# A change to a kernel

A Trainium2 kernel in Tile. Each change is traced through the code before it is run; then its result is given, and at the end why.

## The inputs

From the reference program:

~~~python
D_MODEL = 1024
BATCH = 1
SEQ = 256
DEPTH = 1
N_MEM = 256
D_FF = 2816
NORM_EPS = 1e-6
NEG_INF = -1e30
FORCE_SCORE = 1e4
NSA_HEADS = 8
NSA_GROUPS = 2
NSA_HPG = NSA_HEADS // NSA_GROUPS
NSA_HEAD_DIM = 64
CMP_BLOCK = 32
CMP_STRIDE = 16
CMP_HIDDEN = 256
SEL_BLOCK = 64
SEL_TOPK = 16
WINDOW = 512
WIN_QBLOCK = 128
SEL_QCHUNK = 16
REL_BUCKETS = 32
REL_MAX_DIST = 128
DN_HEADS = 4
DN_HEAD_DIM = 128
DN_CONV = 4
DN_CHUNK = 64
X_HEADS = 4
X_HEAD_DIM = 128
N_BRANCH = 3
NSA_Q = NSA_HEADS * NSA_HEAD_DIM
NSA_KV = NSA_GROUPS * NSA_HEAD_DIM
DN_W = DN_HEADS * DN_HEAD_DIM
X_W = X_HEADS * X_HEAD_DIM
IN_SPLITS = (NSA_Q, 6 * NSA_KV, 3 * NSA_HEADS, 3 * DN_W, DN_HEADS, DN_HEADS, DN_W, X_W)
IN_WIDTH = NSA_Q + 6 * NSA_KV + 3 * NSA_HEADS + 3 * DN_W + 2 * DN_HEADS + DN_W + X_W
DEPTH_2 = 2
D_CONV = D_MODEL // 2
D_POOL = D_MODEL // 2
CONV_K = 31
POOL_WINDOWS = (2, 4, 8, 16)
N_POOL_GROUPS = len(POOL_WINDOWS)
POOL_GROUP = D_POOL // N_POOL_GROUPS
N_BRANCHES = 2
def setup_inputs(seed=0):
    out = dict(first_inputs(seed))
    for name, value in second_inputs(seed + 1).items():
        if name != "x":
            out[name + "_2"] = value
    return out
def setup_inputs(seed=0):
    import zlib
    import numpy as np
    out = dict(_drawn_inputs(seed))
    spreads = {}
    factors = {'ffn1_pre_norm': 2.872,
     'ffn1_post_norm': 4.124,
     'cmp_pos_k': 8.0,
     'dn_out_norm': 3.703,
     'mem_norm': 8.0,
     'mix_post_norm': 4.019,
     'ffn2_pre_norm': 4.852,
     'ffn2_post_norm': 6.469,
     'mixer_norm_g_2': 5.493,
     'b_ada_2': 3.068,
     'conv_b_2': 8.0,
     'conv_ln_g_2': 8.0,
     'conv_ln_b_2': 8.0,
     'b_conv_out_2': 8.0,
     'pool_scale_2': 3.626,
     'ffn_norm_g_2': 3.329,
     'b_router_group_2': 8.0,
     'b_router_expert_2': 8.0}
    for name, (base, spread) in spreads.items():
        noise = np.random.default_rng([zlib.crc32(name.encode()), seed]).standard_normal(out[name].shape)
        drawn = base * np.exp(spread * noise) if base else spread * noise
        out[name] = jnp.asarray(drawn.astype(out[name].dtype))
    for name, factor in factors.items():
        out[name] = (out[name] * factor).astype(out[name].dtype)
    return out
~~~

## The kernel

This version passes the check below. Parts that the changes do not touch are left out, as marked.

~~~python
import ml_dtypes
import numpy as np
from collections import deque
from contextlib import ExitStack
import concourse.bass as bass
import concourse.bacc as bacc
import concourse.tile as tile
from concourse import mybir
from concourse.bass_utils import run_bass_kernel_spmd
F32 = mybir.dt.float32
F32R = mybir.dt.float32r
BF16 = mybir.dt.bfloat16
# ... lines 13 to 15 left out
PSUM = bass.MemoryType.PSUM
T = 256
KD = 8
EPS = 1e-6
def fm(v):
    return np.ascontiguousarray(np.asarray(v).reshape(-1, 128).T)
def blocks(w, order):
# ... lines 23 to 26 left out
    ns = [o[1] for o in order]
    b = w4[ks, ns]
# ... lines 29 to 33 left out
class Packer:
# ... lines 35 to 38 left out
    def add(self, name, arr):
        arr = np.asarray(arr)
        arr = arr.reshape(arr.shape[0], -1)
        if arr.shape[0] < 128:
            arr = np.concatenate([arr, np.zeros((128 - arr.shape[0], arr.shape[1]), np.float32)], 0)
        self.off[name] = (self.width, arr.shape[1])
        self.parts.append(arr)
        self.width += arr.shape[1]
    def array(self):
        return np.ascontiguousarray(np.concatenate(self.parts, 1).astype(np.float32, copy=False))
def pack_ffn(w_gate, w_up, w_down):
    wg = np.asarray(w_gate)
    both = np.concatenate([wg, np.asarray(w_up)], 1)
# ... lines 52 to 56 left out
def bucket(dist):
    exact = 16
    d = np.maximum(dist, 1).astype(np.float32)
    lb = exact + (np.log(d / np.float32(exact)) / np.float32(np.log(128 / exact)) * np.float32(16)).astype(np.int32)
    return np.where(dist < exact, dist, np.minimum(lb, 31))
def const_arrays(base, mix, mixt, mixb):
    base.add("ident", np.eye(128))
    base.add("ones", np.ones((128, 128)))
    base.add("eps", np.full((128, 1), EPS))
    i = np.arange(128)
    same = (i[:, None] // 64) == (i[None, :] // 64)
    mix.add("Amask", ((i[:, None] <= i[None, :]) & same) * 1.0)
    mix.add("Bmask", ((i[:, None] > i[None, :]) & same) * 1.0)
    r, c = i[:, None] % 64, np.arange(64)[None, :]
    mixb.add("identc", (r == c) * 1.0)
    mixb.add("upperc", (r <= c) * 1.0)
# ... lines 73 to 76 left out
    dist = np.arange(384) - 127
    oh = np.zeros((128, 384), np.float32)
    bk = bucket(np.maximum(dist, 0))
    for m in range(384):
        if dist[m] < 0:
            oh[32, m] = 1.0
        else:
            oh[bk[m], m] = 1.0
    mixt.add("onehot", oh)
# ... lines 86 to 94 stand in the diff
MR = 8
YL = 1
LA = 5
MV = 3
TB = 4
NH2 = 10
SB = 2
STB = 1
EX = 11
# ... lines 104 to 121 left out
def pack(inp):
    I = {n: np.asarray(v) for n, v in inp.items()}
    g = {n: Packer() for n in ("base", "pre", "mix", "mixt", "mixb", "l2", "l2b")}
    base, mix = g["base"], g["mix"]
# ... lines 126 to 129 left out
    const_arrays(base, mix, g["mixt"], g["mixb"])
# ... lines 131 to 138 left out
    for base_c in (dn + 512, dn, dn + 1024):
        cols.append(np.arange(base_c, base_c + 512))
    for i in (0, 1, 2, 4):
        cols.append(np.arange(512 + i * 128, 512 + i * 128 + 128))
    for c in range(4):
        cols += [np.arange(c * 64, c * 64 + 64), np.arange((4 + c) * 64, (4 + c) * 64 + 64)]
    cols.append(np.arange(3360, 3872))
    cols.append(np.arange(2848, 3360))
# ... lines 147 to 149 left out
    tk = np.concatenate([np.arange(512 + 3 * 128, 512 + 4 * 128), np.arange(512 + 5 * 128, 512 + 6 * 128),
                         np.arange(1280, 1304), np.arange(2840, 2848)])
    wt = w[:, tk]
# ... lines 153 to 157 left out
    for n in ("nsa", "dn", "mem"):
        wb = I["w_branch_" + n][0]
        if n == "nsa":
            perm = np.concatenate([np.concatenate([np.arange(c * 64, c * 64 + 64), np.arange((4 + c) * 64, (4 + c) * 64 + 64)]) for c in range(4)])
# ... lines 162 to 164 left out
    for n in ("k", "v"):
        w1 = I[f"cmp_{n}_w1"][0]
        d["cw1" + n] = np.ascontiguousarray(w1.reshape(2, 8, 128, 256).transpose(0, 2, 1, 3).reshape(2, 128, 2048))
        w2 = I[f"cmp_{n}_w2"][0].reshape(2, 128, 64).transpose(1, 0, 2)
        if n == "k":
            w2 = np.concatenate([w2, w2], 2)
        mix.add("cw2" + n, w2)
        pos = I["cmp_pos_" + n][0].reshape(16, 2, 64)
        mix.add("pos" + n, pos.transpose(1, 2, 0).reshape(128, 16))
    g["pre"].add("rel", np.concatenate([I["rel_bias"], np.full((1, 8), -1e30, np.float32)], 0))
# ... lines 175 to 192 left out
    for l in range(2):
# ... lines 194 to 209 left out
        pw = q("pool_w").reshape(4, 128, 2, 128).transpose(1, 0, 2, 3)
# ... lines 211 to 218 left out
class Split:
# ... lines 220 to 222 left out
    def __getitem__(self, i):
        if self.parts[i] is None:
# ... lines 225 to 227 left out
            src = self.raw[:, i * hw:(i + 1) * hw]
# ... lines 229 to 239 left out
class Sums:
# ... lines 241 to 245 left out
    def square(self, x):
        sq = self.b.wk.tile([128, T], F32, name="sq", tag=self.b.sq[0], bufs=self.b.sq[1])
        self.b.nc.scalar.activation(sq, x, AF.Square)
        return sq
    def add(self, x):
        self.put(self.square(x))
    def put(self, sq):
        b = self.b
        self.last = b.nc.tensor.matmul(self.ss, lhsT=b.C("ones"), rhs=sq, start=self.i == 0, stop=self.i == self.n - 1)
# ... lines 255 to 271 left out
    def add(self, h):
        b, k = self.b, self.k
        nc = b.nc
        g = b.S(self.gain, k)
        p, q = (self.acc if k == 0 else (b.t1([128, T], "crp"), b.t1([128, T], "crq")))
        nc.scalar.activation(q, h, AF.Square, scale=g)
        nc.vector.scalar_tensor_tensor(p, h, g, self.x[:, k, :], ALU.mult, ALU.mult)
        if k:
            nc.gpsimd.tensor_tensor(self.acc[0], self.acc[0], p, ALU.add)
            nc.vector.tensor_tensor(self.acc[1], self.acc[1], q, ALU.add)
        self.k += 1
    def finish(self):
        self.ps = [self.b.psw([128, T], f"crs{i}") for i in range(2)]
        for i in range(2):
            self.last = self.b.nc.tensor.matmul(self.ps[i], lhsT=self.b.C("ones"), rhs=self.acc[i], start=True, stop=True)
# ... lines 287 to 299 left out
class Body:
    def __init__(self, tc, a, off, es, ring=4, hl=3):
# ... lines 302 to 304 left out
        self.cp = es.enter_context(tc.tile_pool(name="const", bufs=1))
# ... lines 306 to 311 left out
        self.dram = es.enter_context(tc.tile_pool(name="dram", bufs=1, space=bass.MemoryType.DRAM))
        self.tiles = {}
# ... lines 314 to 327 left out
    def phase(self, name, es, n1=6, nw=4, sq=("sq", 2)):
        self.sq = sq
        self.wk = es.enter_context(self.tc.tile_pool(name=name, bufs=2, reuse_waits="tile"))
        self.ps = es.enter_context(self.tc.tile_pool(name=name + "ps", bufs=1, space=PSUM, reuse_waits="tile"))
        self.n1 = n1
        self.nw = nw
    def C(self, name, i=None, n=1):
        t = self.tiles[name]
        return t if i is None else t[:, i:i + n]
# ... lines 337 to 369 left out
    def mm3t(self, out, w, k, n, x, tt, start, stop):
# ... lines 371 to 373 left out
        tk = slice(tt * 128, tt * 128 + 128)
# ... lines 375 to 380 left out
        return self.ps.tile(shape, dt, name=name, tag="w", bufs=self.nw)
# ... lines 382 to 389 left out
        nc.scalar.activation(s, ss_ps, AF.Sqrt, bias=self.C(eps), scale=1.0 / n)
# ... lines 391 to 428 left out
    def half(self, name):
# ... lines 430 to 450 left out
    def ffn_body(self, x, name, u, r, steps, side, mid=None, gap=None, sx=None):
# ... lines 452 to 477 left out
        for j in range(NH):
# ... lines 479 to 488 left out
            sg = self.t1([128, T], "sg")
# ... lines 490 to 524 left out
    def rel_bias(self):
        nc = self.nc
        pr = self.psw([8, 384], "prel")
        oh = self.load(self.a["c_mixt"], 384)
        nc.tensor.matmul(pr, lhsT=self.C("rel")[0:33, :], rhs=oh[0:33, 0:384], start=True, stop=True)
        relr = self.wk.tile([128, 512], F32, name="relr", tag="gr", bufs=2)[0:8, 0:384]
        nc.vector.tensor_copy(relr, pr)
        self.bias = self.dram.tile([8, 384], F32, name="reld")
# ... lines 533 to 540 left out
    def mem_norm(self):
# ... lines 542 to 546 left out
        for k in range(KD):
            u = self.t1([128, T], "u")
# ... lines 549 to 551 left out
    def mem_k(self):
# ... lines 553 to 555 left out
        for sl in range(2):
            w = self.wslot(a["memk"][sl])
            for i in range(2):
                ps = self.psw([128, T], name="mk")
                self.dense(w, i * KD, self.memn, ps)
                nc.scalar.copy(self.mK[:, sl * 2 + i, :], ps)
    def mem_v(self):
        nc, a = self.nc, self.a
        ps = [self.psw([128, 512], name="mv") for _ in range(2)]
# ... lines 565 to 571 left out
        for tt in range(2):
            nc.scalar.copy(self.mV[:, tt, :], ps[tt])
        yield
    def pc(self, shape, name, dt=F32):
        return self.ps.tile(shape, dt, name=name, tag="c", bufs=3)
    def e1(self, shape, name, dt=F32):
        return self.wk.tile(shape, dt, name=name, tag="e1", bufs=3)
    def c4(self, name):
        return self.pc([128, 4, 64], name)
    def h2(self, name):
        return self.wk.tile([128, 4, 64], F32, name=name, tag="h2", bufs=NH2)
    def pn(self, shape, name, dt=F32):
        return self.ps.tile(shape, dt, name=name, tag="n", bufs=2)
# ... lines 585 to 588 left out
    def t4(self, shape, name, dt=F32):
        return self.wk.tile(shape, dt, name=name, tag="t4", bufs=self.n4)
    def t2(self, shape, name, dt=F32):
        return self.wk.tile(shape, dt, name=name, tag="t2", bufs=self.n2)
    def t1(self, shape, name, dt=F32):
        return self.wk.tile(shape, dt, name=name, tag="t1", bufs=self.n1)
    def tr(self, out, in_, ident=None):
        n = in_.shape[0]
        return self.nc.tensor.transpose(out, in_, self.C("ident")[0:n, 0:n])
    def mixer(self, x, r, steps, dbg=None):
        with ExitStack() as es:
            self.phase("mixer", es, nw=3, sq=("g1", 2))
            self.load_consts("mix", self.wk)
            self.load_consts("mixb", self.wk)
            self.n4, self.n2, self.n1 = 8, 6, 3
            self.mixer_body(x, r, steps, dbg)
    def mixer_body(self, x, r, steps, dbg):
        nc, a, C = self.nc, self.a, self.C
# ... lines 607 to 609 left out
        def small(shape, name):
            return wk.tile(shape, F32, name=name, bufs=1)
        ws = [self.split(self.load(a["wtok"][s], 1152), 1152) for s in range(2)]
        V = small([128, 2, 256], "V")
        gab = small([128, 2, 32], "gab")
        ps = [self.psw([128, 288], name="tok") for _ in range(2)]
        for k in range(KD):
            for tt in range(2):
                self.mm3t(ps[tt], ws[k // 4][(k % 4) // 2], (k, k % 2), 288, u, tt, k == 0, k == KD - 1)
        for tt in range(2):
            nc.vector.tensor_copy(gab[:, tt, :], ps[tt][:, 256:288])
            nc.scalar.copy(V[:, tt, :], ps[tt][:, 0:256])
        th = small([128, 2, 28], "th")
        nc.scalar.activation(th[:, :, 0:24], gab[:, :, 0:24], AF.Tanh, scale=0.5)
# ... lines 624 to 630 stand in the diff
        nc.vector.scalar_tensor_tensor(na, z, -1.0, z, ALU.mult, ALU.min)
        ex = small([128, 2, 4], "ex")
        exd = nc.scalar.activation(ex, na, AF.Exp)
        ea = small([128, 4], "ea")
        with self.tc.issue_after(exd.ins):
            nc.scalar.activation(ea, C("alog"), AF.Exp)
        den = small([128, 2, 4], "den")
        nc.vector.tensor_scalar(den, ex, 2.0, None, ALU.add)
        nc.vector.reciprocal(den, den)
        sv = small([128, 2, 4], "sv")
        nc.vector.tensor_tensor(sv, ex, den, ALU.mult)
        s2 = small([128, 2, 4], "s2")
        nc.vector.tensor_tensor(s2, sv, sv, ALU.mult)
        hp = small([128, 2, 4], "hp")
        nc.vector.tensor_scalar(hp, s2, 1.0 / 17, 1.0 / 15, ALU.mult, ALU.add)
        for d in (13, 11, 9, 7, 5, 3, 1):
# ... lines 647 to 653 stand in the diff
        Tb = [self.m4([128, 4, 256], "Tb") for _ in range(2)]
        dap = self.bias[:, :]
        win = a["win"]
        wslots = {}
        def wchunk(ci, name):
            sl = ci // 2
            if sl not in wslots:
                wslots[sl] = self.wslot(win[sl])
            ps = self.psw([128, T], name=name)
# ... lines 663 to 670 stand in the diff
            nc.scalar.activation(y, ps, AF.Copy, scale=C("dnw", ci * 4 + 3))
            for i in (1, 2, 3):
                nc.vector.scalar_tensor_tensor(y[:, i:], ps[:, 0:T - i], C("dnw", ci * 4 + 3 - i), y[:, i:], ALU.mult, ALU.add)
            t = self.t1([128, T], "yt")
            turned = nc.scalar.activation(t, y, AF.Tanh, scale=0.5)
            if ci == TB:
# ... lines 677 to 777 stand in the diff
            X[tt] = self.h2("X")
            nc.vector.transpose(X[tt].rearrange("p h i -> p (h i)"), XT[tt].rearrange("p h i -> p (h i)"))
            XB[tt] = self.t2([128, 4, 128], "XB")
# ... lines 781 to 789 stand in the diff
                Y = self.h2("Y")
                nc.vector.tensor_tensor(Y, prod("py", MT[tt], X[tt]), bc(f"lvl{s}"), ALU.mult)
                if s < 32:
                    nc.vector.tensor_tensor(X[tt], X[tt], prod("px", XT[tt], Y), ALU.subtract)
# ... lines 794 to 843 stand in the diff
        for vi, n in enumerate("kv"):
            F = self.m2([128, 16, 32], "F")
            nc.gpsimd.memset(F[:, :, 30:32], 0.0)
            own = wchunk(12 + vi, "cmp")
            raw = self.e1([128, T], "raw2")
            nc.scalar.copy(raw, own)
            other = self.pn([128, T], "turn")
            nc.tensor.matmul(other[0:64], lhsT=C("ident")[64:128, 64:128], rhs=raw[64:128], start=True, stop=True)
            nc.tensor.matmul(other[64:128], lhsT=C("ident")[0:64, 0:64], rhs=raw[0:64], start=True, stop=True)
            for ps, flip in ((own, 0), (other, 1)):
                for par in range(2):
                    g = par ^ flip
                    pr_ = slice(par * 64, par * 64 + 64)
                    for hf in range(2):
                        src = ps[pr_, hf * 16:hf * 16 + 240].rearrange("p (c j r) -> p j c r", c=15, j=8, r=2)[:, :, :, par]
                        pos = C("pos" + n)[pr_, hf * 8:hf * 8 + 8].unsqueeze(2).to_broadcast([64, 8, 15])
                        nc.vector.tensor_tensor(F[pr_, hf * 8:hf * 8 + 8, g * 15:g * 15 + 15], src, pos, ALU.add)
# ... lines 861 to 868 left out
            nc.scalar.copy(part, pp)
# ... lines 870 to 873 left out
            nc.scalar.activation(tt_, ph, AF.Tanh, scale=0.5)
# ... lines 875 to 877 left out
            for kk in range(2):
                self.tr(pT[:, kk, :], hid[:, kk * 128:kk * 128 + 128])
            hT = self.e1([128, 2, 30], "hT")
            nc.vector.tensor_scalar(hT, pT, 0.5, None, ALU.mult)
            if n == "k":
                pk = self.pn([128, 30], "pkc")
                for kk in range(2):
                    nc.tensor.matmul(pk, lhsT=C("cw2k")[:, kk * 128:kk * 128 + 128], rhs=hT[:, kk, :], start=kk == 0, stop=kk == 1)
                nc.vector.tensor_copy(kcz[0:64, 0, :], pk[0:64, 0:15])
                nc.vector.tensor_copy(kcz[64:128, 1, :], pk[64:128, 15:30])
            else:
                pv = self.pn([15, 2, 64], "pvc")
                for g in range(2):
                    for kk in range(2):
                        nc.tensor.matmul(pv[:, g, :], lhsT=hT[:, kk, g * 15:g * 15 + 15], rhs=C("cw2v")[:, kk * 64:kk * 64 + 64],
                                         start=kk == 0, stop=kk == 1)
                nc.vector.tensor_copy(vc, pv)
        kz = self.m4([128, 2, 2, T], "kz")
        nc.gpsimd.memset(kz, 0.0)
        for br_ in range(2):
            ps = wchunk(14 + br_, "ksw")
            nc.scalar.copy(kz[0:64, br_, 0, :], ps[0:64, :])
            nc.scalar.copy(kz[64:128, br_, 1, :], ps[64:128, :])
# ... lines 901 to 906 left out
        for tt in range(2):
# ... lines 908 to 910 left out
        for tt in range(2):
# ... lines 912 to 915 left out
            mx = small([128, 4, 2], f"cmx{tt}")
            nc.vector.tensor_reduce(mx, lg, AX.X, ALU.max)
            nc.vector.tensor_tensor(lg, lg, mx.unsqueeze(3).to_broadcast([128, 4, 2, nb]), ALU.subtract)
            nc.scalar.activation(lg, lg, AF.Exp)
            sm = small([128, 4, 2], f"csm{tt}")
            nc.vector.tensor_reduce(sm, lg, AX.X, ALU.add)
            nc.vector.reciprocal(sm, sm)
            nc.vector.tensor_tensor(sm, sm, sg[:, tt, 0:8].rearrange("p (a c) -> p c a", a=2), ALU.mult)
# ... lines 924 to 927 left out
        for c in range(4):
            po = self.pn([128, T], "po")
            for tt in range(2):
# ... lines 931 to 933 left out
                if tt == 0:
# ... lines 935 to 938 left out
                    for g in range(2):
                        nc.vector.tensor_tensor(Pv[0][:, :, g, :], pl[0][:, :, g, :],
                                                Tb[g][:, c:c + 1, 127::-1].to_broadcast([128, 2, 128]), ALU.add)
                else:
                    pl, Pg = [], []
                    for b_ in range(2):
# ... lines 945 to 948 left out
                        Pg.append([P2[b_][:, g, :] for g in range(2)])
# ... lines 950 to 956 left out
                for b_, g in grp:
                    nc.scalar.activation(Pg[b_][g], Pg[b_][g], AF.Exp, bias=mx[:, b_, g:g + 1], accum_out=sm[:, b_, g:g + 1])
                nc.vector.reciprocal(sm, sm)
                nc.vector.tensor_tensor(sm, sm, sg[:, tt, 8:24].rearrange("p (b a c) -> p b a c", b=2, a=2)[:, :, :, c], ALU.mult)
# ... lines 961 to 965 left out
                for kt in range(nkt):
                    pT = self.pn([128, 2, 2, 128], "pT")
                    for b_, g in grp:
                        self.tr(pT[:, b_, g, :], Pg[b_][g][:, kt * 128:kt * 128 + 128])
                    t = self.m2([128, 2, 2, 128], "PT")
                    (nc.scalar.copy if kt else nc.vector.tensor_copy)(t, pT)
                    PT.append(t)
                pcT = self.pn([15, 2, 128], "pcT")
                for g in range(2):
                    self.tr(pcT[0:nb, g, :], Pc[:, tt, c, g, 0:nb])
                PcT = self.e1([15, 2, 128], "PcT")
                nc.scalar.copy(PcT[0:nb], pcT[0:nb])
# ... lines 978 to 986 left out
        if dbg:
            dbg("oN", nh.bitcast(F32))
            dbg("oD", dnh.bitcast(F32))
        mh, ml = self.m4([128, 4, T], "mh", F32R), self.m4([128, 4, T], "ml", F32R)
        for h in range(4):
            ps = wchunk(20 + h, "mq")
            qm = self.wk.tile([128, T], F32, name="qm", tag="qm", bufs=3)
            nc.scalar.copy(qm, ps)
# ... lines 995 to 1002 left out
            for tt in range(2):
                nc.scalar.activation(P[:, tt, :], pl[:, tt, :], AF.Exp, bias=mx[:, tt:tt + 1], scale=DN_SCALE, accum_out=sm[:, tt:tt + 1])
# ... lines 1005 to 1008 left out
            for kt in range(2):
                for tt in range(2):
                    self.tr(pT[:, kt, tt * 128:tt * 128 + 128], P[:, tt, kt * 128:kt * 128 + 128])
            PT = self.m2([128, 2, 256], "PTm")
            nc.vector.tensor_copy(PT, pT)
            po = self.pn([128, T], "pom")
            for kt in range(2):
                nc.tensor.matmul(po, lhsT=self.mV[:, kt, h * 128:h * 128 + 128], rhs=PT[:, kt, :], start=kt == 0, stop=kt == 1)
            self.xsplit(po, mh[:, h, :], ml[:, h, :])
# ... lines 1018 to 1032 stand in the diff
            nc.scalar.activation(t, ps, AF.Tanh, scale=0.5)
            nc.vector.scalar_tensor_tensor(z4[:, h, :], t, 1.0, ps, ALU.add, ALU.mult)
# ... lines 1035 to 1048 stand in the diff
            G = [self.wk.tile([128, 4, T], F32, name="G", tag="G", bufs=4) for _ in range(2)]
            for c2 in range(4):
                w = self.wslot(a["wbg"][bi * 4 + c2])
                for i in range(2):
                    ps = self.psw([128, T], name="bg")
                    self.dense(w, i * KD, u, ps)
                    nc.scalar.activation(G[c2 // 2][:, (c2 % 2) * 2 + i, :], ps, AF.Tanh, scale=0.5)
            return G
        def branch(n, G, xs):
            for sl in range(2):
                wb = self.wslot(a["wb_" + n][sl])
                for i in range(4):
                    ps = self.psw([128, T], name="br")
# ... lines 1062 to 1073 left out
        for sl, i, t in branch("dn", G1, (dnh, dnl)):
            nc.vector.tensor_tensor(t, t, G0[sl][:, i, :], ALU.add)
            mg.append(t)
        mgh = [self.t4([128, 4, T], "mgh", F32R) for _ in range(2)]
        mgl = [self.t4([128, 4, T], "mgl", F32R) for _ in range(2)]
        for ci in range(KD):
            h_, l_ = mgh[ci // 4][:, ci % 4, :], mgl[ci // 4][:, ci % 4, :]
            nc.scalar.mul(h_, mg[ci], 0.5)
            nc.vector.scalar_tensor_tensor(l_, mg[ci], 0.5, h_.bitcast(F32), ALU.mult, ALU.subtract)
# ... lines 1083 to 1085 left out
        for sl in range(4):
            w = self.wslot(a["wout"][sl])
            ps = (self.pc if sl < 2 else self.pn)([128, 2, T], "ho")
            for i in range(2):
                for k in range(KD):
                    self.mm3(ps[:, i, :], w, i * KD + k, (mgh[k // 4], mgl[k // 4]), k % 4, k == 0, k == KD - 1)
                hs.append(ps[:, i, :])
# ... lines 1093 to 1099 left out
    def ada(self, l):
        nc, a, C = self.nc, self.a, self.C
# ... lines 1102 to 1104 left out
        for r in range(3):
            acc = self.wk.tile([128, 2048], F32, name="adaacc", tag="adaacc", bufs=1)
            for k in range(KD):
                w = self.load(a[f"ada{l}"][r * KD + k])
                for h in range(2):
                    c = slice(h * 1024, h * 1024 + 1024)
# ... lines 1111 to 1117 left out
            for b in range(4):
                nc.tensor.matmul(ps[b * 32:b * 32 + 32], lhsT=C("ones")[:, 0:32], rhs=acc[:, b * 512:b * 512 + 512], start=True, stop=True)
            row = self.wk.tile([128, 512], F32, name="row", tag="row", bufs=1)
            nc.scalar.copy(row, ps)
            pt = self.psw([128, 4, 128], "adat")
            for j in range(4):
                self.tr(pt[:, j, :], row[:, j * 128:j * 128 + 128])
            nc.vector.tensor_copy(mod[:, r * 16:r * 16 + 16].rearrange("p (b j) -> p j b", j=4), pt[:, :, 0:128:32])
# ... lines 1126 to 1139 left out
    def mixer2(self, x, l, r, dbg=None):
        with ExitStack() as es:
            self.soon = es.enter_context(self.tc.tile_pool(name=f"l{l}early", bufs=2, reuse_waits="tile"))
# ... lines 1143 to 1148 left out
        return self.ps.tile(shape, F32, name=name, tag="x4", bufs=4)
    def mixer2_body(self, x, l, r, dbg):
        nc, a, C, wk = self.nc, self.a, self.C, self.wk
# ... lines 1152 to 1159 left out
        def chunk(ci, name, alloc=self.psw):
# ... lines 1161 to 1189 left out
        for c in range(4):
            pg = chunk(2 * c, "cg")
# ... lines 1192 to 1201 left out
                nc.tensor.matmul(mu, lhsT=C("ones"), rhs=acc[:, c, :], start=c == 0, stop=c == 3)
        def spread():
            ss = self.psw([128, T], "vss")
            for c in range(4):
                nc.vector.scalar_tensor_tensor(acc[:, c, :], mu, -1.0 / 512, acc[:, c, :], ALU.mult, ALU.add)
                sq = wk.tile([128, T], F32, name="sq", tag="sq", bufs=2)
                nc.scalar.activation(sq, acc[:, c, :], AF.Square)
                nc.tensor.matmul(ss, lhsT=C("ones"), rhs=sq, start=c == 0, stop=c == 3)
            return ss
        for ci in range(16):
# ... lines 1212 to 1231 left out
        def norm():
# ... lines 1233 to 1237 left out
            for c in range(4):
# ... lines 1239 to 1241 left out
                cl.parts.append(self.soon.tile([128, T], F32R, name="cl", tag="cacc", bufs=4))
# ... lines 1243 to 1247 left out
        ln = norm()
# ... lines 1249 to 1279 left out
        for j, ci in enumerate(order):
# ... lines 1281 to 1307 left out
        def route(n):
            for tt in range(2):
                tk = slice(tt * 128, tt * 128 + 128)
                turned = self.tr(xt[tt][n // 4][:, n % 4, :], x[:, n, tk])
            for tt in range(2):
                tk = slice(tt * 128, tt * 128 + 128)
# ... lines 1314 to 1330 left out
        nc, C = self.nc, self.C
        self.wra = C("wr")
        ps = self.psw([128, 36], "crow")
# ... lines 1334 to 1337 left out
        nc.vector.tensor_tensor(self.crow, ps, C("br"), ALU.add)
        w = self.wra.rearrange("p (k n) -> p k n", n=36)
        nc.vector.tensor_tensor(w, w, C(f"modA{l}", 8, 8).unsqueeze(2).to_broadcast([128, KD, 36]), ALU.mult)
    def router(self, rp, xt, s4, l):
        nc, C = self.nc, self.C
# ... lines 1343 to 1352 left out
        nc.scalar.activation(r, r, AF.Sqrt, bias=C("eps"), scale=1.0 / 1024)
        nc.vector.reciprocal(r, r)
        lg = sm([128, 2, 36])
        for tt in range(2):
# ... lines 1357 to 1363 left out
        gl = lg[:, :, 0:4]
        el = lg[:, :, 4:36].rearrange("p t (g j) -> p t g j", g=4)
        def first(v, m, n):
# ... lines 1367 to 1370 left out
            t, t2, o = sw(sh), sm(sh[:-1]), sm(sh)
# ... lines 1372 to 1379 left out
        def groups():
# ... lines 1381 to 1385 left out
            dg, eg, pg = sm([128, 2, 4]), sm([128, 2, 4]), sm([128, 2])
# ... lines 1387 to 1410 left out
        ohg, eg, pg = done["g"]
# ... lines 1412 to 1415 left out
        pk = self.psw([128, 2, 32], "rank")
# ... lines 1417 to 1422 left out
        def rest():
            nc.vector.tensor_reduce(pg, eg, AX.X, ALU.add)
            nc.vector.reciprocal(pg, pg)
            e2, w1, w2 = sm([128, 2, 4]), sm([128, 2, 4]), sm([128, 2, 4])
# ... lines 1427 to 1434 left out
            c4 = cov.rearrange("p t (g j) -> p t g j", g=4)
# ... lines 1436 to 1451 left out
        for tt in range(2):
# ... lines 1453 to 1464 left out
    def moe_body(self, x, l, nxt, st):
        nc, a, C, wk = self.nc, self.a, self.C, self.wk
# ... lines 1467 to 1486 left out
        def up(p):
# ... lines 1488 to 1496 left out
            pt = self.psw([128, 256 + NE], "sT")
# ... lines 1498 to 1506 left out
            sg = self.t1([128, T], "sg")
# ... lines 1508 to 1511 left out
        def dn(p, ST, cw, ac):
            wd = [self.load(a[f"edn{l}"][p, q]) for q in range(4)]
            pt = self.psw([128, 2, 128], "aT")
# ... lines 1515 to 1570 left out
        sq = []
        for q in last:
            old, sq = sq, []
# ... lines 1574 to 1582 left out
    def sums(self, name, keepwarm=0):
        return Sums(self, KD, name, keepwarm=keepwarm)
    def overflow(self, x, l):
        nc, a, C, wk = self.nc, self.a, self.C, self.wk
        rv = nc.values_load(self.cmi[0:1, 0:1], min_val=0, max_val=512)
        with self.tc.If(rv > CAP):
# ... lines 1589 to 1598 left out
            for e in range(32):
# ... lines 1600 to 1607 left out
                ro = wk.tile([128, T], F32, name="ovrow", tag="Xe", bufs=4)
                nc.vector.tensor_copy(ro, pr_)
                at = []
                for j in range(2):
                    pu = self.psw([128, 2, T], "ovu")
# ... lines 1613 to 1616 left out
                    sg = wk.tile([128, T], F32, name="ovs", tag="Xe", bufs=4)
# ... lines 1618 to 1628 left out
        nc, C = self.nc, self.C
# ... lines 1630 to 1703 left out
~~~

## The check

Each version is built for the chip and then run in the instruction-level simulator with its race detector on. The run must end, and the outputs must be finite and agree with the reference within bounds. A version can fail by a data race, a semaphore race, a deadlock, NaN or inf, wrong values, a read of memory that it has not written, or a refusal by the build. The simulator fills memory that was never written with NaN and refuses most reads of bytes that still belong to an earlier tile. Tile gives a tile its slot at its first write; tiles of one tag take their slots in the order in which the code first writes them, while other ready work may be reordered; a deadlock over slots is found when the kernel is built.

## Change 1, to the kernel above

~~~diff
--- before.py
+++ after.py
@@ -86,9 +86,7 @@
     mix.add("sel32", (i[:, None] % 32 == np.arange(32)[None, :]) * 1.0)
     mix.add("hasblk", (i >= 31)[:, None] * 1.0)
     base.add("eps4", np.full((128, 1), 4 * EPS))
-    oc = np.zeros((128, 15), np.float32)
-    oc[:, 7] = 1.0
-    mix.add("onecol", oc)
+    mix.add("half", (i[:, None] // 64 == np.arange(2)[None, :]) * 1.0)
 DN_SCALE = 128 ** -0.5
 CAP = 32
 NE = 128 // CAP
@@ -624,7 +622,6 @@
         nc.scalar.activation(th[:, :, 24:28], gab[:, :, 28:32], AF.Tanh, scale=0.5)
         sg = small([128, 2, 28], "sgate")
         nc.vector.tensor_scalar(sg, th, 0.5, 0.5, ALU.mult, ALU.add)
-        beta = sg[:, :, 24:28]
         z = small([128, 2, 4], "z")
         nc.vector.tensor_tensor(z, gab[:, :, 24:28], C("dtb").unsqueeze(1).to_broadcast([128, 2, 4]), ALU.add)
         na = small([128, 2, 4], "na")
@@ -647,7 +644,9 @@
             nc.vector.tensor_tensor(hp, hp, s2, ALU.mult)
             nc.vector.tensor_scalar(hp, hp, 1.0 / d, None, ALU.add)
         nc.vector.tensor_tensor(hp, hp, sv, ALU.mult)
-        ld = small([128, 2, 4], "ld")
+        bl = small([128, 2, 2, 4], "bl")
+        nc.vector.tensor_copy(bl[:, 0], sg[:, :, 24:28])
+        ld = bl[:, 1]
         nc.vector.tensor_scalar(z, z, 0.0, None, ALU.max)
         nc.vector.scalar_tensor_tensor(ld, hp, 2.0, z, ALU.mult, ALU.add)
         nc.vector.scalar_tensor_tensor(ld, ld, -1.0, ea.unsqueeze(1).to_broadcast([128, 2, 4]), ALU.mult, ALU.mult)
@@ -663,8 +662,7 @@
             self.dense(wslots[sl], (ci % 2) * KD, u, ps)
             return ps
         self.share = SM
-        kq = self.t4([128, 4, T], "dk"), self.t4([128, 4, T], "dq")
-        dv = self.t4([128, 4, T], "dv")
+        dk, dq, dv = (self.t4([128, 2, 4, 2, 64], n) for n in ("dk", "dq", "dv"))
         for ci in range(12):
             ps = wchunk(ci, "dn")
             y = self.t1([128, T], "y")
@@ -677,101 +675,109 @@
                 with self.tc.issue_after(turned.ins):
                     for g in range(2):
                         nc.sync.dma_start(Tb[g], bass.AP(tensor=dap.tensor, offset=dap.offset + g * 1536, ap=[[1, 128], [384, 4], [1, 256]]))
-            dst = (kq + (dv,))[ci // 4][:, ci % 4, :]
-            nc.vector.scalar_tensor_tensor(dst, t, 1.0, y, ALU.add, ALU.mult)
-        pr = self.pc([128, 2, 4], "kss")
-        for h in range(4):
-            sq = self.t1([128, T], "sqk")
-            nc.scalar.activation(sq, kq[0][:, h, :], AF.Square)
-            for tt in range(2):
-                nc.tensor.matmul(pr[:, tt, h:h + 1], lhsT=sq[:, tt * 128:tt * 128 + 128], rhs=C("ones")[:, 0:1], start=True, stop=True)
+            dst = (dk, dq, dv)[ci // 4][:, ci % 4 // 2, :, ci % 2, :]
+            chunks = lambda v: v.rearrange("p (n i) -> p n i", i=64)
+            nc.vector.scalar_tensor_tensor(dst, chunks(t), 1.0, chunks(y), ALU.add, ALU.mult)
+        HP = [(i, slice(i * 64, i * 64 + 64)) for i in range(2)]
+        bc = lambda n: C(n).unsqueeze(1).to_broadcast([128, 4, 64])
+        over = lambda v, n: v.unsqueeze(2).to_broadcast([128, 4, n])
+        def toks(tt, cp):
+            return slice(tt * 128 + cp * 64, tt * 128 + cp * 64 + 64)
+        def idx(i):
+            return i // 2, i % 2
+        bn, ln = small([128, 2, 4], "bn"), small([128, 2, 4], "ln")
+        for cp, c in HP:
+            pr = self.pc([128, 2, 2, 2], "bln")
+            for hp, b in HP:
+                for kind in range(2):
+                    nc.tensor.matmul(pr[b, kind], lhsT=C("ident")[c, c], rhs=bl[c, kind, :, hp::2], start=True, stop=True)
+            nc.vector.tensor_copy(bn[:, :, cp::2], pr[:, 0])
+            nc.vector.tensor_copy(ln[:, :, cp::2], pr[:, 1])
+        kss, qss = self.pc([128, 2, 4], "kss"), self.pc([128, 2, 4], "qss")
+        for src, ps in ((dk, kss), (dq, qss)):
+            for h in (0, 2, 1, 3):
+                sq = self.t1([128, T], "sqk")
+                nc.scalar.activation(sq.rearrange("p (n i) -> p n i", i=64), src[:, h // 2, :, h % 2, :], AF.Square)
+                for tt in range(2):
+                    for cp in range(2):
+                        i = h // 2 * 2 + cp
+                        nc.tensor.matmul(ps[HP[h % 2][1], tt, i:i + 1], lhsT=sq[:, toks(tt, cp)], rhs=C("ones")[:, 0:1], start=True, stop=True)
         rk = small([128, 2, 4], "rk")
-        nc.scalar.activation(rk, pr, AF.Sqrt, bias=C("eps4"), scale=1.0)
+        nc.scalar.activation(rk, kss, AF.Sqrt, bias=C("eps4"), scale=1.0)
         nc.vector.reciprocal(rk, rk)
-        pr = self.pc([4, T], "qss")
-        for h in range(4):
-            sq = self.t1([128, T], "sqq")
-            nc.scalar.activation(sq, kq[1][:, h, :], AF.Square)
-            nc.tensor.matmul(pr, lhsT=C("onecol")[:, 7 - h:11 - h], rhs=sq, start=h == 0, stop=h == 3)
-        qss = small([4, T], "qss")
-        nc.vector.tensor_scalar(qss, pr, 128 * EPS, 512 * EPS * EPS, ALU.mult, ALU.add)
-        dk, dq = kq
-        if dbg:
-            dbg("dk", dk); dbg("dq", dq); dbg("ld", ld); dbg("beta", sg)
-        gct, bk = small([128, 2, 12], "gct"), small([128, 2, 4], "bk")
-        nc.vector.tensor_tensor(bk, beta, rk, ALU.mult)
-        rU = []
-        bc = lambda n: C(n).unsqueeze(1).to_broadcast([128, 4, 64])
-        Ald = []
+        qn = small([128, 2, 4], "qn")
+        nc.vector.tensor_scalar(qn, qss, 128 * EPS, 512 * EPS * EPS, ALU.mult, ALU.add)
+        pg = self.pc([128, 2, 8], "pg")
+        nc.tensor.matmul(pg[:, 0], lhsT=C("Amask"), rhs=ln.rearrange("p t i -> p (t i)"), start=True, stop=True)
+        nc.tensor.matmul(pg[:, 1], lhsT=C("Bmask"), rhs=ln.rearrange("p t i -> p (t i)"), start=True, stop=True)
+        ge = small([128, 2, 2, 4], "ge")
+        nc.scalar.activation(ge.rearrange("p a t i -> p a (t i)"), pg, AF.Exp)
+        bk, gk, gl, hb = (small([128, 2, 4], n) for n in ("bk", "gk", "gl", "hb"))
+        nc.vector.tensor_scalar(hb, bn, 0.5, None, ALU.mult)
+        nc.vector.tensor_tensor(bk, bn, rk, ALU.mult)
+        nc.vector.tensor_tensor(gk, ge[:, 0], bk, ALU.mult)
+        nc.vector.tensor_tensor(gl, ge[:, 1], rk, ALU.mult)
+        Ald, rU = [], []
         for tt in range(2):
-            A4 = self.t2([128, 4, 128], "A4")
-            for h in range(4):
-                nc.gpsimd.tensor_scalar(A4[:, h, :], C("Amask"), ld[:, tt, h:h + 1], None, ALU.mult)
-            Ald.append(A4)
-            pg = self.pc([128, 8], "pg")
-            nc.tensor.matmul(pg[:, 0:4], lhsT=C("Amask"), rhs=ld[:, tt, :], start=True, stop=True)
-            nc.tensor.matmul(pg[:, 4:8], lhsT=C("Bmask"), rhs=ld[:, tt, :], start=True, stop=True)
-            nc.scalar.activation(gct[:, tt, 0:8], pg, AF.Exp)
-            nc.vector.tensor_tensor(gct[:, tt, 8:12], gct[:, tt, 0:4], bk[:, tt, :], ALU.mult)
-            nc.vector.tensor_tensor(gct[:, tt, 4:8], gct[:, tt, 4:8], rk[:, tt, :], ALU.mult)
+            Ald.append(self.h2("A4"))
+            nc.gpsimd.tensor_tensor(Ald[tt], bc("upperc"), over(ln[:, tt], 64), ALU.mult)
+        for tt in range(2):
             rU.append(self.h2("rU"))
-            nc.gpsimd.tensor_tensor(rU[tt], bc("upperc"), rk[:, tt, :].unsqueeze(2).to_broadcast([128, 4, 64]), ALU.mult)
-        hb = small([128, 2, 4], "hb")
-        nc.vector.tensor_scalar(hb, beta, 0.5, None, ALU.mult)
-        pb = self.pc([4, T], "pb")
-        for tt in range(2):
-            self.tr(pb[:, tt * 128:tt * 128 + 128], bk[:, tt, :])
-        br = small([4, T], "br")
+            nc.gpsimd.tensor_tensor(rU[tt], bc("upperc"), over(rk[:, tt], 64), ALU.mult)
+        pb = self.pc([8, 128], "pb")
+        self.tr(pb, bk.rearrange("p t i -> p (t i)"))
+        br = small([8, 128], "br")
         nc.scalar.copy(br, pb)
         kb, kd, vb = self.t4([128, 2, 4, 128], "kb"), self.t4([128, 2, 4, 128], "kd"), self.t4([128, 2, 4, 128], "vb")
-        qd = self.t4([128, 4, T], "qd")
+        qd = self.t4([128, 2, 4, 2, 64], "qd")
         qkT = self.wk.tile([128, 2, 4, 64], F32, name="qkT", bufs=1)
-        egl = small([128, 4, 4], "egl")
+        egl = small([128, 2, 4, 2], "egl")
         XT, X, MT, XB = [None] * 2, [None] * 2, [None] * 2, [None] * 2
-        BLK = [(c, slice(c * 64, c * 64 + 64)) for c in range(2)]
         for tt in range(2):
-            tk = slice(tt * 128, tt * 128 + 128)
-            pk = self.pc([128, 4, 128], "pk")
-            for h in range(4):
-                self.tr(pk[:, h, :], dk[:, h, tk])
-            for h in range(4):
-                nc.scalar.activation(kb[:, tt, h, :], pk[:, h, :], AF.Copy, scale=gct[:, tt, 8 + h:9 + h])
-                nc.vector.tensor_scalar(kd[:, tt, h, :], pk[:, h, :], gct[:, tt, 4 + h:5 + h], None, ALU.mult)
-            pv = self.pc([128, 4, 128], "pv")
-            for h in range(4):
-                self.tr(pv[:, h, :], dv[:, h, tk])
-            for h in range(4):
-                nc.scalar.activation(vb[:, tt, h, :], pv[:, h, :], AF.Copy, scale=hb[:, tt, h:h + 1])
-            pgb = self.pc([128, 4, 128], "pgb")
-            nc.tensor.matmul(pgb, lhsT=C("ones"), rhs=Ald[tt], start=True, stop=True)
-            eg = self.t2([128, 4, 128], "eg")
+            def turn(v, name):
+                ps = self.pc([128, 4, 128], name)
+                for i in range(4):
+                    h2, cp = idx(i)
+                    self.tr(ps[:, i, :], v[:, h2, 2 * tt + cp].rearrange("p a i -> p (a i)"))
+                return ps
+            pk = turn(dk, "pk")
+            for i in range(4):
+                nc.scalar.activation(kb[:, tt, i, :], pk[:, i, :], AF.Copy, scale=gk[:, tt, i:i + 1])
+            nc.vector.tensor_tensor(kd[:, tt], pk, over(gl[:, tt], 128), ALU.mult)
+            pv = turn(dv, "pv")
+            for i in range(4):
+                nc.scalar.activation(vb[:, tt, i, :], pv[:, i, :], AF.Copy, scale=hb[:, tt, i:i + 1])
+            pgb = self.pc([128, 4, 2, 64], "pgb")
+            for hp, b in HP:
+                nc.tensor.matmul(pgb[:, :, hp, :], lhsT=C("half")[:, hp:hp + 1].to_broadcast([128, 128]), rhs=Ald[tt], start=True, stop=True)
+            eg = self.t2([128, 4, 2, 64], "eg")
             nc.scalar.activation(eg, pgb, AF.Exp)
-            nc.gpsimd.tensor_copy(egl[:, :, 2 * tt:2 * tt + 2], eg.rearrange("p h (c i) -> p h c i", c=2)[:, :, :, 63])
-            nc.vector.tensor_tensor(qd[:, :, tk], dq[:, :, tk], eg, ALU.mult)
+            nc.gpsimd.tensor_copy(egl[:, tt].rearrange("p i a -> p (i a)"), eg.rearrange("p i a t -> p (i a) t")[:, :, 63])
+            two = lambda v: v.rearrange("p b c a i -> p b (c a i)")
+            nc.vector.tensor_tensor(two(qd[:, :, 2 * tt:2 * tt + 2]), two(dq[:, :, 2 * tt:2 * tt + 2]),
+                                    eg.rearrange("p (b c) a i -> p b (c a i)", b=2), ALU.mult)
             pd = self.c4("pd")
-            for c, b in BLK:
-                nc.tensor.matmul(pd[b], lhsT=C("Bmask")[:, b], rhs=Ald[tt][:, :, b], start=True, stop=True)
+            nc.tensor.matmul(pd, lhsT=C("Bmask"), rhs=Ald[tt], start=True, stop=True)
             ET = self.h2("ET")
             nc.scalar.activation(ET, pd, AF.Exp)
             EI = self.h2("EI")
             nc.gpsimd.tensor_tensor(EI, ET, rU[tt], ALU.mult)
-            pq = self.c4("pq")
-            for h in range(4):
-                for c, b in BLK:
-                    nc.tensor.matmul(pq[b, h, :], lhsT=dk[:, h, tk][:, b], rhs=dq[:, h, tk][:, b], start=True, stop=True)
-            nc.vector.tensor_tensor(qkT[:, tt, :, :], EI, pq, ALU.mult)
+            def pairs(name, v):
+                ps = self.c4(name)
+                for i in range(4):
+                    h2, cp = idx(i)
+                    for hp, b in HP:
+                        nc.tensor.matmul(ps[b, i, :], lhsT=dk[:, h2, 2 * tt + cp, hp, :], rhs=v[:, h2, 2 * tt + cp, hp, :], start=True, stop=True)
+                return ps
+            nc.vector.tensor_tensor(qkT[:, tt, :, :], EI, pairs("pq", dq), ALU.mult)
             pbb = self.c4("pbb")
-            for h in range(4):
-                for c, b in BLK:
-                    nc.tensor.matmul(pbb[b, h, :], lhsT=C("ident")[0:4, h:h + 1].to_broadcast([4, 64]), rhs=br[:, tk][:, b], start=True, stop=True)
+            for i in range(4):
+                for hp, b in HP:
+                    nc.tensor.matmul(pbb[b, i, :], lhsT=C("ident")[0:8, tt * 4 + i:tt * 4 + i + 1].to_broadcast([8, 64]), rhs=br[:, b], start=True, stop=True)
             nc.vector.tensor_tensor(ET, EI, bc("strictc"), ALU.mult)
             nc.vector.tensor_tensor(ET, ET, pbb, ALU.mult)
-            pkk = self.c4("pkk")
-            for h in range(4):
-                for c, b in BLK:
-                    nc.tensor.matmul(pkk[b, h, :], lhsT=dk[:, h, tk][:, b], rhs=dk[:, h, tk][:, b], start=True, stop=True)
             MT[tt] = self.h2("MT")
-            nc.vector.tensor_tensor(MT[tt], ET, pkk, ALU.mult)
+            nc.vector.tensor_tensor(MT[tt], ET, pairs("pkk", dk), ALU.mult)
             XT[tt] = self.h2("XT")
             nc.gpsimd.tensor_tensor(XT[tt], MT[tt], bc("lvl1T"), ALU.mult)
             nc.gpsimd.tensor_tensor(XT[tt], bc("identc"), XT[tt], ALU.subtract)
@@ -781,9 +787,9 @@
             nc.gpsimd.memset(XB[tt], 0.0)
         def prod(name, w, v):
             ps = self.c4(name)
-            for h in range(4):
-                for c, b in BLK:
-                    nc.tensor.matmul(ps[b, h, :], lhsT=w[b, h, :], rhs=v[b, h, :], start=True, stop=True)
+            for i in range(4):
+                for hp, b in HP:
+                    nc.tensor.matmul(ps[b, i, :], lhsT=w[b, i, :], rhs=v[b, i, :], start=True, stop=True)
             return ps
         for s in (2, 4, 8, 16, 32):
             for tt in range(2):
@@ -794,50 +800,56 @@
                     nc.vector.transpose(XT[tt].rearrange("p h i -> p (h i)"), X[tt].rearrange("p h i -> p (h i)"))
                 else:
                     pt = prod("pt", Y, XT[tt])
-                    for c, b in BLK:
+                    for hp, b in HP:
                         nc.vector.tensor_tensor(XB[tt][b, :, b], XT[tt][b], pt[b], ALU.subtract)
         uu, w2 = self.t4([128, 2, 4, 128], "uu"), self.t4([128, 2, 4, 128], "w2")
         for tt in range(2):
             pu = self.pc([128, 4, 128], "pu")
-            for h in range(4):
-                nc.tensor.matmul(pu[:, h, :], lhsT=XB[tt][:, h, :], rhs=vb[:, tt, h, :], start=True, stop=True)
+            for i in range(4):
+                nc.tensor.matmul(pu[:, i, :], lhsT=XB[tt][:, i, :], rhs=vb[:, tt, i, :], start=True, stop=True)
             nc.scalar.copy(uu[:, tt], pu)
             pw = self.pc([128, 4, 128], "pw")
-            for h in range(4):
-                nc.tensor.matmul(pw[:, h, :], lhsT=kb[:, tt, h, :], rhs=XB[tt][:, h, :], start=True, stop=True)
+            for i in range(4):
+                nc.tensor.matmul(pw[:, i, :], lhsT=kb[:, tt, i, :], rhs=XB[tt][:, i, :], start=True, stop=True)
             nc.scalar.copy(w2[:, tt], pw)
-        oT = self.t4([128, 4, T], "oT")
+        on = self.t4([128, 4, 2, 128], "on")
+        so = small([128, 2, 4], "so")
         state = None
         for n in range(4):
-            tt, hf = n // 2, n % 2
-            b = slice(hf * 64, hf * 64 + 64)
+            tt, cp = n // 2, n % 2
+            u_ = uu[:, tt, cp::2, :]
             if state is None:
-                vn = uu[:, tt]
+                vn = u_
             else:
-                p1 = self.pc([128, 4, 128], "p1")
+                p1 = self.pc([128, 2, 128], "p1")
                 for h in range(4):
-                    nc.tensor.matmul(p1[b, h, :], lhsT=w2[:, tt, h, b], rhs=state[:, h, :], start=True, stop=True)
-                vn = self.t2([128, 4, 128], "vn")
-                nc.vector.tensor_tensor(vn[b], uu[b, tt], p1[b], ALU.subtract)
-            p2 = self.pc([128, 4, 64], "p2")
-            for h in range(4):
+                    h2, hp = idx(h)
+                    nc.tensor.matmul(p1[HP[hp][1], h2, :], lhsT=w2[:, tt, h2 * 2 + cp, HP[hp][1]], rhs=state[:, h, :], start=True, stop=True)
+                vn = self.t1([128, 2, 128], "vn")
+                nc.vector.tensor_tensor(vn, u_, p1, ALU.subtract)
+            p2 = self.pc([128, 2, 128], "p2")
+            for h2 in range(2):
                 if state is not None:
-                    nc.tensor.matmul(p2[:, h, :], lhsT=state[:, h, :], rhs=qd[:, h, n * 64:n * 64 + 64], start=True, stop=False)
-                nc.tensor.matmul(p2[:, h, :], lhsT=vn[b, h, :], rhs=qkT[b, tt, h, :], start=state is None, stop=True)
-            nc.scalar.copy(oT[:, :, n * 64:n * 64 + 64], p2)
+                    for hp, b in HP:
+                        nc.tensor.matmul(p2[b, h2, :], lhsT=qd[:, h2, n, hp, :], rhs=state[:, 2 * h2 + hp, :], start=True, stop=False)
+                for hp, b in HP:
+                    nc.tensor.matmul(p2[b, h2, :], lhsT=qkT[b, tt, h2 * 2 + cp, :], rhs=vn[b, h2, :], start=state is None, stop=True)
+            nc.scalar.copy(on[:, n], p2)
+            for h2 in range(2):
+                sq = self.t1([128, 128], "sqo")
+                nc.scalar.activation(sq, on[:, n, h2, :], AF.Square, accum_out=so[:, tt, h2 * 2 + cp:h2 * 2 + cp + 1])
             if n < 3:
-                p3 = self.pc([128, 4, 128], "p3")
-                for h in range(4):
-                    nc.tensor.matmul(p3[:, h, :], lhsT=kd[b, tt, h, :], rhs=vn[b, h, :], start=True, stop=True)
                 ns = self.t2([128, 4, 128], "state")
-                if state is None:
-                    nc.vector.tensor_copy(ns, p3)
-                else:
-                    for h in range(4):
-                        nc.vector.scalar_tensor_tensor(ns[:, h, :], state[:, h, :], egl[:, h, n:n + 1], p3[:, h, :], ALU.mult, ALU.add)
+                for hp, b in HP:
+                    p3 = self.pc([128, 2, 128], "p3")
+                    for h2 in range(2):
+                        nc.tensor.matmul(p3[:, h2, :], lhsT=kd[b, tt, h2 * 2 + cp, :], rhs=vn[b, h2, :], start=True, stop=True)
+                    if state is None:
+                        nc.vector.tensor_copy(ns[:, hp::2, :], p3)
+                    else:
+                        for h2 in range(2):
+                            nc.vector.scalar_tensor_tensor(ns[:, 2 * h2 + hp, :], state[:, 2 * h2 + hp, :], egl[:, tt, h2 * 2 + cp, hp:hp + 1], p3[:, h2, :], ALU.mult, ALU.add)
                 state = ns
-        if dbg:
-            dbg("oT", oT)
         kcz = small([128, 2, 15], "kcz")
         nc.vector.memset(kcz, 0.0)
         vc = small([15, 2, 64], "vc")
@@ -1018,15 +1030,12 @@
         if dbg:
             dbg("oM", mh.bitcast(F32))
         z4 = self.t4([128, 4, T], "z4")
-        pso = self.pc([4, T], "pso")
-        for h in range(4):
-            sq = self.t1([128, T], "sqo")
-            nc.scalar.activation(sq, oT[:, h, :], AF.Square)
-            nc.tensor.matmul(pso, lhsT=C("onecol")[:, 7 - h:11 - h], rhs=sq, start=h == 0, stop=h == 3)
-        ro = self.t1([4, T], "ro")
-        nc.vector.scalar_tensor_tensor(ro, pso, 1.0 / 128, qss, ALU.mult, ALU.add)
+        ro = small([128, 2, 4], "ro")
+        nc.vector.scalar_tensor_tensor(ro, so, 1.0 / 128, qn, ALU.mult, ALU.add)
         nc.scalar.activation(ro, ro, AF.Sqrt)
         nc.vector.reciprocal(ro, ro)
+        for n in range(4):
+            nc.vector.tensor_tensor(on[:, n], on[:, n], ro[:, n // 2, n % 2::2].unsqueeze(2).to_broadcast([128, 2, 128]), ALU.mult)
         for h in range(4):
             ps = wchunk(24 + h, "zc")
             t = self.wk.tile([128, T], F32, name="zt", tag="g1", bufs=2)
@@ -1035,14 +1044,12 @@
         dnh, dnl = self.t4([128, 4, T], "dnh", F32R), self.t4([128, 4, T], "dnl", F32R)
         for h in range(4):
             nc.vector.tensor_scalar(z4[:, h, :], z4[:, h, :], C("dn_out_norm"), 0.5, ALU.mult, ALU.mult)
-            nc.gpsimd.tensor_tensor(z4[:, h, :], z4[:, h, :], oT[:, h, :], ALU.mult)
         for h2 in range(2):
-            rb = self.pc([128, 2, T], "rbo")
-            for j in range(2):
-                h = h2 * 2 + j
-                nc.tensor.matmul(rb[:, j, :], lhsT=C("ident")[0:4, h:h + 1].to_broadcast([4, 128]), rhs=ro, start=True, stop=True)
+            pt = self.pc([128, 2, T], "pto")
+            for n in range(4):
+                self.tr(pt[:, :, n * 64:n * 64 + 64], on[:, n, h2, :])
             tgt = z4[:, h2 * 2:h2 * 2 + 2, :]
-            nc.vector.tensor_tensor(tgt, tgt, rb, ALU.mult)
+            nc.vector.tensor_tensor(tgt, tgt, pt, ALU.mult)
             self.xsplit(tgt, dnh[:, h2 * 2:h2 * 2 + 2, :], dnl[:, h2 * 2:h2 * 2 + 2, :])
         self.share = SG
         def gates(bi):
~~~

### Trace

**Step 1. The hunks in order.**
- Constants: `onecol` (15 columns) goes and `half` (2 columns) comes, in group mix.
- Gates: `beta` goes; `bl` [128,2,2,4] holds beta in `bl[:, 0]` and `ld` in `bl[:, 1]`.
- Projections: `dk`, `dq`, `dv` become [128, 2(h2), 4(n), 2(hp), 64], tag t4.
- Preparation: partitions become (hp, time), index i = 2*h2+cp; `bn`, `ln`, `qn`, `ge`, `gk`, `gl` are new; A4 moves from tag t2 to h2; `br` is [8,128].
- Per-tt block: `turn`, `pairs`, strided `pgb`, one-matmul `pd`, new layouts of `egl` and `qd`.
- `prod`, `uu`, `w2`: names only.
- Recurrence: `p1`, `p2`, `p3`, `vn` (now t1), `on`, `so`.
- Tail: `ro` is [128,2,4], `on` is scaled, and transposes into `pto` replace `rbo`.

**Step 2. Constants and names.** `half[i, j]` is 1 where i//64 == j, shape 128x2, and `add` takes it unpadded. `C("half")[:, hp:hp+1]` reads it. Both printed uses of `onecol` are removed. The Python name `hp` is rebound by `for hp, b in HP`, but the tile `hp` is last read by `ld, hp, 2.0, z`, which is earlier. `u` stays intact for `wchunk`, because the new name is `u_`. Left-out lines might still read removed names; the printed ones do not.

**Step 3. Writers of `bl`.** `tensor_copy(bl[:, 0], sg[:, :, 24:28])` is [128,2,4] to [128,2,4]. `ld = bl[:, 1]` is written by two DVE lines before the matmuls. Every element has a writer.

**Step 4. Does `bln` mix row tiles in one bank?** Trip cp=0: lhsT and rhs both start at partition 0 (K=64), and outputs go to partitions 0 and 64. Trip cp=1 uses rows 64:128 and a new `pr`. The PSUM page of the Trainium skill warns about two TensorE writes from different row tiles into one bank; each `pr` sees only one. The two kinds in one quadrant both use start=True and neither accumulates later, so cleared bits cost nothing. Value: `bn[hp*64+t, tt, 2*h2+cp]` is beta at token cp*64+t of head 2*h2+hp, since `hp::2` picks heads hp and hp+2 and `cp::2` stores h2=0,1.

**Step 5. Squared norms.** For h=3, tt=1, cp=1: i=3, output partitions 64:128, lhsT tokens 192:256. Four heads by two tt by two cp make 16 writes on half-partitions, covering 2x8 columns. Both tiles are filled before `rk` and `qn` read them. Tag c has 3 slots: pr0, pr1, kss, then qss takes pr0's slot, which the copies to `bn`/`ln` freed; pg takes pr1's, and pb can take kss's after `rk`. No wait turns backwards.

**Step 6. Decays.** `Amask` and `Bmask` are limited to equal i//64, which now means equal hp, so `pg` holds the prefix and suffix sums within a chunk. `ge` flattened is [128,2,8], matching pg. `Ald[k,i,t]` is ln where t_k <= t. `pgb[:, :, hp, :]` sums it over that hp's partitions and broadcasts to 128 rows: the prefix at t. `pd` with `Bmask` gives the sum over m+1..t of the same hp. Entries with t<m give exp(0), and rU's `upperc` zeroes them. The second start=True of `pgb` clears bits only; the first half's data stays, as the PSUM page says.

**Step 7. Per-tt layout.** `turn` writes rows (hp,t) and columns of features; `kd[:, tt]` is [128,4,128] against `over(gl[:, tt],128)`, with one PSUM input. `egl[:, tt]` flat is 8 elements; `eg...[:, :, 63]` is 8. `two(qd)` is [128,2,256] in order c a i; eg with b=2 gives the same. `pbb` takes row tt*4+i of `br`, whose rows come from `bk` flattened (t i): it agrees. GpSimd touches only SBUF here (`Ald`, `rU`, `egl`).

**Step 8. Does A4 in tag h2 run out of 10 slots?** In program order: Ald0, Ald1, rU0, rU1, then ET, EI, MT, XT, X of tt=0 make 9. After that trip Ald1, rU1, MT0, XT0, X0 remain: 5. Trip tt=1 adds five, at most 10, with Ald1 and rU1 dying on the way. Later six lasting tiles plus Y fit. The tag holds.

**Step 9. The recurrence.** n=0: `vn = uu[:, 0, 0::2, :]`, i = 0 and 2, i.e. h2 = 0, 1. `p2[b,h2]` is a single start=True matmul. n=1: `p1[b,h2,:]` uses w2 columns of hp and state 2*h2+hp, filling all 128 partitions. In `p2` the h2=0 groups open on partitions 0:64 and then 64:128, different quadrants, and close before h2=1 opens. The h2=1 start clears only finished groups' bits. Could the closing matmuls (rows 0:64 and rows 64:128) collide in p2's bank? Their outputs are in different quadrants, and the measured error needs one bank x quadrant. `p3` has full-partition outputs from different row tiles, but a separate tile per hp. n=3 skips p3. State h = 2*h2+hp via `ns[:, hp::2, :]`; the decay `egl[:, tt, h2*2+cp, hp]` matches.

**Step 10. Slots of t1.** vn is 256 fp32, as wide as T. In code order vn, sqo, sqo occupy 3, and the squares free at once; the next vn needs p3's results but a sqo slot is free. In the t4 sequence, w2 and `on` follow eight tiles and take slots of dk, dq or dv, whose reads are over. `on` now overlaps `dnh`, `dnl` and `z4`: four of eight. Other holders of t4 in left-out lines cannot be counted.

**Step 11. The tail.** `so[:, tt, 2*h2+cp]` is written for n=0..3 and h2=0,1: all 8 columns. `ro` mixes so/128 and `qn`, with the same layout. The scale for n=3 is `ro[:, 1, 1::2]`, i = 1 and 3. `tr(pt[:, :, 192:256], on[:, 3, h2, :])` writes columns (hp,t) into head 2*h2+hp, time 192..255, and z4's pair is in that order. The output is [128,2,64] against a 128-wide input: equal in count, different in rank. Whether the builder's transpose compares ranks cannot be seen. The PSUM page's stepped-output fault concerns 1- and 2-byte elements; this is fp32.

**Step 12. Space.** `qss` and half of `br` go (about 1.5 KiB), with small tiles in return. No growth.

**Step 13. Weighing.** No fault was found. The riskiest new access is `p2`'s paired accumulation, closed by its two groups lying in different quadrants (`p2[b, h2, :]`); the transpose into a strided 3-D output is the remaining doubt about the build. The forecast is that it should pass.

Verdict before the run: it passes the check (chance of passing: 77 in 100).

### Result

The version passed the check.

## Why change 1 passed

A near version failed with a data race:

~~~text
PsumBankConflict: PSUM bank conflict (core 0): PE WRITE(bln_3441) and the earlier PE WRITE(bln_3441) both use PSUM bank 3, partitions 0-31, and nothing orders them: the earlier instruction is PE instruction #2128 and engine PE is only synchronized with PE instructions through #2054. PSUM collision: two Tensor Engine matmuls from different row tiles (stationary operands at SBUF partitions 0 and 64, tiling mode 64x64) write the same PSUM bank quadrant (partitions 0-63 and 0-63) without ordering. The PE array runs different row tiles of one tiling mode concurrently; on trn2 this is NRT error 1004 (PSUM_COLLISION) at 4 or more fp32 columns per matmul and silently wrong sums at 1-2 columns.
[cut]
~~~

From that version to this one:

~~~diff
--- before.py
+++ after.py
@@ -686,12 +686,12 @@
         def idx(i):
             return i // 2, i % 2
-        pr = self.pc([128, 2, 2, 2, 2], "bln")
+        bn, ln = small([128, 2, 4], "bn"), small([128, 2, 4], "ln")
         for cp, c in HP:
+            pr = self.pc([128, 2, 2, 2], "bln")
             for hp, b in HP:
                 for kind in range(2):
-                    nc.tensor.matmul(pr[b, kind, :, :, cp], lhsT=C("ident")[c, c], rhs=bl[c, kind, :, hp::2], start=True, stop=True)
-        bn, ln = small([128, 2, 4], "bn"), small([128, 2, 4], "ln")
-        nc.vector.tensor_copy(bn, pr[:, 0].rearrange("p t h c -> p t (h c)"))
-        nc.vector.tensor_copy(ln, pr[:, 1].rearrange("p t h c -> p t (h c)"))
+                    nc.tensor.matmul(pr[b, kind], lhsT=C("ident")[c, c], rhs=bl[c, kind, :, hp::2], start=True, stop=True)
+            nc.vector.tensor_copy(bn[:, :, cp::2], pr[:, 0])
+            nc.vector.tensor_copy(ln[:, :, cp::2], pr[:, 1])
         kss, qss = self.pc([128, 2, 4], "kss"), self.pc([128, 2, 4], "qss")
         for src, ps in ((dk, kss), (dq, qss)):
@@ -829,12 +829,10 @@
                 nc.vector.tensor_tensor(vn, u_, p1, ALU.subtract)
             p2 = self.pc([128, 2, 128], "p2")
-            if state is not None:
-                for h in range(4):
-                    h2, hp = idx(h)
-                    nc.tensor.matmul(p2[HP[hp][1], h2, :], lhsT=qd[:, h2, n, hp, :], rhs=state[:, h, :], start=True, stop=False)
-            for h in range(4):
-                h2, hp = idx(h)
-                b = HP[hp][1]
-                nc.tensor.matmul(p2[b, h2, :], lhsT=qkT[b, tt, h2 * 2 + cp, :], rhs=vn[b, h2, :], start=state is None, stop=True)
+            for h2 in range(2):
+                if state is not None:
+                    for hp, b in HP:
+                        nc.tensor.matmul(p2[b, h2, :], lhsT=qd[:, h2, n, hp, :], rhs=state[:, 2 * h2 + hp, :], start=True, stop=False)
+                for hp, b in HP:
+                    nc.tensor.matmul(p2[b, h2, :], lhsT=qkT[b, tt, h2 * 2 + cp, :], rhs=vn[b, h2, :], start=state is None, stop=True)
             nc.scalar.copy(on[:, n], p2)
             for h2 in range(2):
~~~

The easiest place to break is `bln`. Its stationary operand `C("ident")[c, c]` starts at partition 0 for cp=0 and at 64 for cp=1, and both trips write partitions 0:64 and 64:128. The rule, in the message and on the Trainium skill's PSUM page, is that two row tiles of one tiling mode may not write one bank quadrant unordered. Here `pr = self.pc([128, 2, 2, 2], "bln")` stands inside `for cp, c in HP:`, so each row tile gets its own PSUM tile, and two live tiles do not share a bank.

The near version made one `pr` before the loop and parted the trips only by column, `pr[b, kind, :, :, cp]`. The message matches: stationary partitions 0 and 64, both writing partitions 0-63 (likely the hp=0 writes of the two trips). Each matmul has 2x2 = 4 columns, the count at which the message gives error 1004 on trn2.

The second hunk guards `p2`, 1 KiB in one bank. In the near version all four start=True matmuls came first, so h=2 and h=3 cleared the written bits of h=0 and h=1, whose closing matmuls would then overwrite the state term (not run). This version finishes each h2 first. Its closing matmuls, from rows 0:64 and 64:128, write different quadrants.

The trace in hindsight. The forecast was right. Step 4 decided it: it names the row tiles 0 and 64 and that each `pr` sees only one. Step 9 closes `p2` by order and quadrant, and `p3` by a separate tile per hp.

Step 13 is false where it says `p2` is "closed by its two groups lying in different quadrants": there are four groups, two per quadrant, and the h2 loop order, which step 9 states, keeps those two apart. The near version had the same quadrants.

The pass settles, for build and simulator, step 11's doubt about a [128,2,64] transpose output, step 10's uncounted t4 holders and step 2's left-out uses of removed names; those three rested on lines or builder rules not printed.

To carry over. When a change repacks matmul outputs by partition half, list for each PSUM tile which stationary start partitions write each quadrant, and where row tiles of one tiling mode would write the same quadrant unordered, give each row tile its own PSUM tile. Where groups share a bank quadrant, check that one finishes accumulating before the next start=True.
